# A change to a kernel

A Trainium2 kernel in raw Bass. Each change is traced through the code before it is run; then its result is given, and at the end why.

## The inputs

From the reference program:

~~~python
D_MODEL = 1024
BATCH = 1
SEQ = 2048
DEPTH = 1
DEC_BATCH = 8
DEC_SEQ = 4
PAST_LEN = 16384
PAGE_SIZE = 128
N_META = 16
W_A = D_MODEL // 2
W_B = D_MODEL - W_A
A_HEADS = 8
A_HEAD_DIM = W_A // A_HEADS
CONV_W = 4
RG_C = 8.0
B_HEADS = 4
B_DK = W_B // B_HEADS
B_DV = W_B // B_HEADS
CHUNK = 64
D_FF = 4 * D_MODEL
IN_COLS = 2 * W_A + 4 * W_B
EPS = 1e-6
F_MIN = 1e-30
kernel_name = "hymba_rglru_hgrn2_decoder_step"
_drawn_inputs = setup_inputs
def setup_inputs(seed: int = 0) -> dict:
    key = jax.random.key(seed)
    ks = jax.random.split(key, 24)
    nrm = jax.random.normal
    f32 = jnp.float32
    u_a = jax.random.uniform(ks[13], (DEPTH, W_A), f32, 0.9, 0.999)
    return {
        "x_prompt": nrm(ks[0], (BATCH, SEQ, D_MODEL), f32),
        "x_sample": nrm(ks[1], (DEC_BATCH, DEC_SEQ, D_MODEL), f32),
        "state_rglru_h": 0.5 * nrm(ks[2], (DEPTH, DEC_BATCH, W_A), f32),
        "state_rglru_conv": nrm(ks[3], (DEPTH, DEC_BATCH, CONV_W - 1, W_A), f32),
        "state_hgrn2": 0.3 * nrm(ks[4], (DEPTH, DEC_BATCH, B_HEADS, B_DK, B_DV), f32),
        "meta_tokens": nrm(ks[5], (N_META, D_MODEL), f32),
        "ln_mix": 1.0 + 0.02 * nrm(ks[6], (DEPTH, D_MODEL), f32),
        "w_in": nrm(ks[7], (DEPTH, D_MODEL, IN_COLS), f32) * D_MODEL ** -0.5,
        "conv_w": nrm(ks[8], (DEPTH, CONV_W, W_A), f32) * CONV_W ** -0.5,
        "conv_b": 0.02 * nrm(ks[9], (DEPTH, W_A), f32),
        "w_rg_a": nrm(ks[10], (DEPTH, A_HEADS, A_HEAD_DIM, A_HEAD_DIM), f32) * A_HEAD_DIM ** -0.5,
        "b_rg_a": 0.02 * nrm(ks[11], (DEPTH, A_HEADS, A_HEAD_DIM), f32),
        "w_rg_x": nrm(ks[12], (DEPTH, A_HEADS, A_HEAD_DIM, A_HEAD_DIM), f32) * A_HEAD_DIM ** -0.5,
        "b_rg_x": 0.02 * nrm(ks[14], (DEPTH, A_HEADS, A_HEAD_DIM), f32),
        "rg_lambda": jnp.log(u_a / (1.0 - u_a)),
        "hgrn_lb": 0.5 * nrm(ks[15], (DEPTH, W_B), f32),
        "hgrn_norm": 1.0 + 0.02 * nrm(ks[16], (DEPTH, B_DV), f32),
        "w_out": nrm(ks[17], (DEPTH, D_MODEL, D_MODEL), f32) * D_MODEL ** -0.5,
        "ln_mlp": 1.0 + 0.02 * nrm(ks[18], (DEPTH, D_MODEL), f32),
        "w_up": nrm(ks[19], (DEPTH, D_MODEL, D_FF), f32) * D_MODEL ** -0.5,
        "w_down": nrm(ks[20], (DEPTH, D_FF, D_MODEL), f32) * D_FF ** -0.5,
        "ln_final": 1.0 + 0.02 * nrm(ks[21], (D_MODEL,), f32),
    }
def setup_inputs(seed=0):
    import zlib
    import numpy as np
    out = dict(_drawn_inputs(seed))
    spreads = {}
    factors = {'meta_tokens': 4.618,
     'b_rg_a': 8.0,
     'b_rg_x': 8.0,
     'hgrn_norm': 6.452,
     'ln_mlp': 3.385,
     'ln_final': 2.757}
    for name, (base, spread) in spreads.items():
        noise = np.random.default_rng([zlib.crc32(name.encode()), seed]).standard_normal(out[name].shape)
        drawn = base * np.exp(spread * noise) if base else spread * noise
        out[name] = __import__('jax').numpy.asarray(drawn.astype(out[name].dtype))
    for name, factor in factors.items():
        out[name] = (out[name] * factor).astype(out[name].dtype)
    return out
~~~

## The kernel

This version passes the check below. Parts that the changes do not touch are left out, as marked.

~~~python
from contextlib import ExitStack
import numpy as np
import concourse.bass as bass
from concourse import mybir
F32 = mybir.dt.float32
F32R = mybir.dt.float32r
I32 = mybir.dt.int32
ALU = mybir.AluOpType
ACT = mybir.ActivationFunctionType
P = 128
DM = 1024
KB = DM // P
META, SEQ = 16, 2048
NSEQ, SLEN = 8, 4
NSMP = NSEQ * SLEN
HEADS = 4
CH = 128
LEVELS = 7
DIRECT = 6
BLK = 32
HALF = BLK // 2
TAPS = 4
FF_GROUPS = 4
GROUPS = 8
PAIRS = 4
PASSES = 3
HALVES = 28
STREAM = GROUPS * HALVES
# ... lines 29 to 35 stand in the diff
TH = [1024, META + SEQ - 1024 + NSMP]
NP = [1024, META + SEQ - 1024]
# ... lines 38 to 40 left out
TMAX = TH[1]
MW = [328, 352, 360]
# ... lines 43 to 51 left out
NCH = 8
V, G, XA, F, Q = range(5)
GA0, OUT0, MLP0 = 20, 24, 32
# ... lines 55 to 59 left out
FIRST_BLOCKS = 2
# ... lines 61 to 69 left out
X, Z, Y, V_ = range(4)
# ... lines 71 to 88 stand in the diff
    return PRODUCTS * (GROUPS * q + g) + k + 1
def up_no(q, g, i, j):
    return product_no(q, g, UP_SEQ[abreast(q, g)].index((i, j)))
def down_no(q, g, j, i):
    return product_no(q, g, UPS + len(ORDER) * j + ORDER.index(i))
def take_no(q, g, j, i):
    return len(ORDER) * (PAIRS * (GROUPS * q + g) + j) + ORDER.index(i) + 1
def act_no(q, g, j, name):
    seq = A_SEQ[abreast(q, g)]
    return len(seq) * (GROUPS * q + g) + seq.index((j, name)) + 1
def dve_no(q, g, j, name):
    seq = D_SEQ[abreast(q, g)]
    return len(seq) * (GROUPS * q + g) + seq.index((j, name)) + 1
# ... lines 102 to 104 left out
    at = h % HALVES
# ... lines 106 to 125 left out
    return sum(len(s_) for s_ in RIGHT_D[:q]) + RIGHT_D[q].index((name, kb)) + 1
# ... lines 127 to 136 left out
        first, blks = blks[:FIRST_BLOCKS], blks[FIRST_BLOCKS:]
        yield from ((blk, t) for t in range(NT[p]) for blk in first)
    yield from ((blk, t) for blk in blks for t in range(NT[p]))
# ... lines 140 to 147 left out
FT = 120
# ... lines 149 to 230 left out
    at, n = {}, 0
# ... lines 232 to 244 left out
def build(nc, ins, outs):
    (xT, wall, par_d, wra_d, wrx_d, h0_d, cs_d, ss_d, ident_d, mask_d, smask_d) = ins
# ... lines 247 to 249 left out
    up_sums = nc.dram_tensor("up_sums", [GROUPS, 4, 2, P, HW], F32, kind="Internal").ap()
    down_sums = nc.dram_tensor("down_sums", [GROUPS, 4, PAIRS, P, QW], F32, kind="Internal").ap()
    x1_d = nc.dram_tensor("x1_d", [KB, P, TH[0] + TH[1]], F32, kind="Internal").ap()
    bn_d = nc.dram_tensor("bn_d", [KB, P, MW[1]], F32, kind="Internal").ap()
    with ExitStack() as ctx:
        def sb(name, shape, dt=F32, stack=ctx):
            return stack.enter_context(nc.sbuf_tensor(name, shape, dt))
        def sem(name):
            return ctx.enter_context(nc.semaphore(name))
# ... lines 259 to 277 left out
        tmp = sb("tmp", [P, 2, 512])
# ... lines 279 to 300 left out
                xs = sb("xs", [P, KB, TMAX], stack=r2)
# ... lines 302 to 330 left out
        bank = [ctx.enter_context(nc.psum_tensor(f"bank{j}", [P, 512], F32)) for j in range(4)]
        aux = [ctx.enter_context(nc.psum_tensor(f"aux{j}", [P, 512], F32)) for j in range(4)]
        w_in = [sem("w_in0"), sem("w_in1")]
        w_split = sem("w_split")
# ... lines 335 to 340 stand in the diff
        bank_free = [sem(f"bank_free{j}") for j in range(4)]
# ... lines 342 to 388 left out
        h_act = sem("h_act")
        h_dve = sem("h_dve")
        product_done = sem("product_done")
        product_read = sem("product_read")
        basis = sem("basis")
        unmixed = sem("unmixed")
# ... lines 395 to 410 left out
        def blocks_of(g):
            group, e = divmod(g, 2)
            return MLP0 + 16 * group, PAIRS * e
        def up_source(g, i, j):
            b0, e = blocks_of(g)
# ... lines 416 to 420 left out
        def down_source(g, j, i):
            b0, e = blocks_of(g)
            if i in (1, 2):
                return wall[b0 + KB + j][:, P * e + QW * (i - 1):P * e + QW * i]
# ... lines 425 to 430 stand in the diff
        def unused_half(eng, h):
            if h < 4 or STREAM <= h < STREAM + 4:
                eng.wait_ge(unit_done, out_no(h // STREAM, KB - 2 + h % 4 // 2, 2) + 1)
# ... lines 434 to 437 left out
        def consumed(eng, p, n):
            if n < OUT0:
                eng.wait_ge(unit_done, unit_no(p, n, NT[p] - 1) + 1)
            else:
                eng.wait_ge(unit_done, out_no(p, n - OUT0, 2) + 1)
# ... lines 443 to 450 left out
        def quadrants(q, j):
            return acc(q, j, 0), acc(q, j, 1), acc(q, j + PAIRS, 0), acc(q, j + PAIRS, 1)
# ... lines 453 to 473 left out
        def operand(q, i, j):
            w = MW[q]
            at = 8 + 2 * i + j
            return dense_[:, at * w:(at + 1) * w], dense_[:, (14 + at) * w:(15 + at) * w]
        def hb(q, i):
            w = MW[q]
            if q == 0:
                return dense_f[:, (36 + i) * w:(37 + i) * w]
            return hb_late[:, i * w:(i + 1) * w]
# ... lines 483 to 496 left out
        def group_bank(q, s, b):
            if s == 0:
                return bank[b]
            a = AUX[(min(q, 1), "N2", 0)]
            return aux[(a + {X: 3, Z: 0, Y: 1, V_: 2}[b]) % 4]
# ... lines 502 to 529 left out
        def _(sync):
            def load(n):
                sync.dma_start(w_st[:, n % 2, :], wall[n]).then_inc(w_in[n % 2], 16)
            def load_half(h):
                q, at = divmod(h, STREAM)
                g, at = divmod(at, HALVES)
                dst = w_place(w_st, h)
# ... lines 537 to 543 stand in the diff
                    j, i = divmod(2 * (at - UPS) + d, len(ORDER))
                    sync.dma_start(dst[:, QW * d:QW * (d + 1)],
                                   down_source(g, j, ORDER[i])).then_inc(w_half[h % 4], 16)
            def keep(m, slot):
                sync.dma_start(kept_hi[m], w_hi[:, slot, :].bitcast(F32)).then_inc(w_kept[slot], 16)
# ... lines 549 to 577 left out
            for n in range(MLP0):
# ... lines 579 to 581 left out
                else:
                    for h in range(2):
                        load_half(2 * (n + 2 - MLP0) + h)
                keep(n, n % 2)
# ... lines 586 to 591 stand in the diff
            sync.wait_ge(x_ready, tile_no(1, NT[1] - 1, KB - 1))
# ... lines 593 to 627 left out
        def _(pool):
# ... lines 629 to 633 left out
            def split(n):
                slot = n % 2
                pool.wait_ge(w_split, n + 1)
                pool.tensor_tensor(w_lo[:, slot, :], w_st[:, slot, :], w_hi[:, slot, :].bitcast(F32),
                                   ALU.subtract).then_inc(w_ready, 1)
            def split_half(h):
# ... lines 640 to 672 stand in the diff
            def sum_steps(s, g0, g1):
                for back, make in enumerate((sum_copies, sum_low, sum_three, sum_four)):
                    if g0 <= s - back < g1:
                        make(s - back)
            pool.wait_ge(x_in[KB - 4], 16)
            c1, w1 = TILES[0][1]
            for b in range(0, KB, 2):
# ... lines 680 to 693 stand in the diff
                pool.wait_ge(x_sq, square_no(1, 0, b))
                if b > 1:
                    pool.wait_ge(x_acc, acc_no(1, 0, b) - 1)
                pool.tensor_tensor(rs[:, 0:th], rs[:, 0:th] if b > 1 else sq[0][:, 0:th], sq[b % 2][:, 0:th],
                                   ALU.add).then_inc(x_acc, 1)
            def reload(m, slot):
                pool.dma_start(w_hi[:, slot, :], kept_hi[m]).then_inc(w_again[slot], 16)
# ... lines 701 to 718 stand in the diff
        @block.tensor
        def _(pe):
# ... lines 721 to 725 left out
            def products(u, slot, hi, lo, c0, n, korder, js, ready=None, count=None):
                ps = bank[u % 4][:, 0:n]
                for j in js:
# ... lines 729 to 735 left out
                    mm = pe.matmul(ps, wl, xh, start=False, stop=(j == 7))
# ... lines 737 to 927 left out
            for p in range(2):
# ... lines 929 to 972 left out
                def up_product(q, g, k):
# ... lines 974 to 982 left out
                    elif g or q == 2:
                        last = {X: 2, Z: 4, Y: 3, V_: 6}[b]
                        pe.wait_ge(product_read, take_no(q if g else 1, (g - 1) % GROUPS, j + 2, last))
                    elif j == 0:
                        evacuated(pe, out_no(q, KB - 1, 2) - 3 + b)
# ... lines 988 to 994 stand in the diff
                    for kb in range(4):
                        if g == 0 and j == 0:
                            pe.wait_ge(r_dve, rd_no(q, f"lo{RIGHT[i]}", kb))
# ... lines 998 to 1025 stand in the diff
                            up_product(part, g, n)
                            if g == 0 and n == 1:
                                if part == 0:
                                    norm_sum(0, 2)
# ... lines 1030 to 1040 stand in the diff
                last_spread(t)
        @block.scalar
        def _(act):
# ... lines 1044 to 1058 left out
            def load_x(p, dst, b):
                x0 = TH[0] * p
                act.dma_start(dst[:, b, 0:TH[p]], xT[b, :, x0:x0 + TH[p]]).then_inc(x_in[b], 16)
# ... lines 1062 to 1070 left out
            def input_square(p, b):
                act.wait_ge(x_in[b], 16 * (2 * p + 1))
                if b >= 2:
                    act.wait_ge(x_acc, acc_no(p, 0, b - 2))
                fn(sq[b % 2][:, 0:TH[p]], xs[:, b, 0:TH[p]], ACT.Square).then_inc(x_sq, 1)
# ... lines 1076 to 1084 left out
            def turn(p, t, ns):
                c0, w = KEPT[p][t]
                act.wait_ge(unit_done, unit_no(p, OUT0 - 1, t) + 1)
                for n in ns:
# ... lines 1089 to 1094 left out
                    fn(a_hi[:, b, c0:c0 + w], xy[:, b, c0:c0 + w], ACT.Copy).then_inc(y_hi, 1)
            def final_square(q, j, i):
# ... lines 1097 to 1103 stand in the diff
                    act.wait_ge(f_sum, final_no(q, j, i) - depth)
                fn(f_square(q, n), acc(q, b + j, t), ACT.Square).then_inc(f_sq, 1)
# ... lines 1106 to 1109 left out
            def round_x(p, t, bs=range(KB)):
                c0, w = TILES[p][t]
                for b in bs:
                    act.wait_ge((x_in2 if t and not p else x_in)[b], 16 * (1 if t and not p else 2 * p + 1))
                    fn(a_hi[:, b, c0:c0 + w], xs[:, b, c0:c0 + w], ACT.Copy,
                       scale=col("ln_mix", b)).then_inc(x_hi, 1)
# ... lines 1116 to 1273 left out
            for p in range(2):
# ... lines 1275 to 1359 left out
                def front(q, g, j):
                    act.wait_ge(product_done, up_no(q, g, 1, j))
                    if g == 0 and q < 2:
                        act.wait_ge(b_sum, sum_no(q, KB - 1, 2))
                    fn(tmp[:, j, 0:MW[q]], group_bank(q, j, X)[:, 0:MW[q]], ACT.Copy, scale=-1.0).then_inc(h_act, 1)
                def step(out, in_, func, **kw):
                    fn(out, in_, func, **kw).then_inc(h_act, 1)
                def own(q, g, j, name):
                    act.wait_ge(h_act, act_no(q, g, j, name))
# ... lines 1369 to 1408 stand in the diff
                        round_half(h)
                def back_x1(q):
                    act.wait_ge(r_dve, rd_no(q, "lo6", 3))
# ... lines 1412 to 1456 left out
                def middle_root(t):
                    act.wait_ge(n_sum, t + 1)
                    fn(f_total(1, t), group_bank(2, 1, (V_, Y)[t])[:, 0:MW[1]], ACT.Sqrt, bias=eps[:, 0:1],
# ... lines 1460 to 1491 stand in the diff
                                right_all(2, "hi0")
                            elif at == 20:
# ... lines 1494 to 1504 stand in the diff
                    if p == 0 and 1 < m < KB - 1 and t == 0:
# ... lines 1506 to 1520 left out
                    if t > 1 - p:
                        part = 0 if m < 4 else 1 if m < 6 else 2
# ... lines 1523 to 1542 left out
                for part in ((0,), (1, 2))[p]:
                    for g in range(GROUPS):
                        if g == 0:
                            rest_of_right(part)
                        if g == 1 and part < 2:
                            back_x1(part)
                        if part == 0 and g == 5:
# ... lines 1550 to 1557 stand in the diff
                                act.dma_start(y_d[b, :, c0:c0 + MW[1]], acc(1, b, t)).then_inc(stored, 16)
# ... lines 1559 to 1572 stand in the diff
                last_roots(t)
# ... lines 1574 to 1576 left out
        def _(dve):
            tt, ts, stt = dve.tensor_tensor, dve.tensor_scalar, dve.scalar_tensor_tensor
# ... lines 1579 to 1655 left out
            def rest_of_x(p, t, bs=range(KB)):
                c0, w = TILES[p][t]
                for b in bs:
                    dve.wait_ge(x_hi, tile_no(p, t, b))
                    stt(a_lo[:, b, c0:c0 + w], xs[:, b, c0:c0 + w], col("ln_mix", b),
                        a_hi[:, b, c0:c0 + w].bitcast(F32), ALU.mult, ALU.subtract).then_inc(x_ready, 1)
# ... lines 1662 to 1887 left out
            for p in range(2):
# ... lines 1889 to 2045 left out
                        right_steps(1, ("lo0", 0), ("lo0", 3))
# ... lines 2047 to 2049 left out
                def step(ins):
                    ins.then_inc(h_dve, 1)
                def squared(q, g, j, name):
                    dve.wait_ge(h_act, act_no(q, g, j, name))
                def own(q, g, j, name):
                    dve.wait_ge(h_dve, dve_no(q, g, j, name))
                def low(q, i, j, src, sign=None):
                    hi, lo = operand(q, i, j)
                    if sign:
                        return stt(lo, src, sign, hi.bitcast(F32), ALU.mult, ALU.subtract)
                    return tt(lo, src, hi.bitcast(F32), ALU.subtract)
                def gather(q, g, j, i):
                    s_ = tmp[:, j, 0:MW[q]]
                    dve.wait_ge(product_done, up_no(q, g, i, j))
                    if i == 5:
                        squared(q, g, j, "s")
                    else:
                        own(q, g, j, {7: "sZ", 6: "sY"}[i])
                    step(tt(s_, s_, group_bank(q, j, BANK[i])[:, 0:MW[q]], ALU.subtract))
                def middle(q, g, j):
                    squared(q, g, j, "hi5")
# ... lines 2071 to 2107 stand in the diff
                               6: (x22, ALU.subtract), 2: (x11, ALU.add), 3: (x12, ALU.subtract),
                               4: (x21, ALU.add)}[i]
                    if i == 1 and g:
                        dve.wait_ge(product_read, take_no(q, g - 1, j, 4))
                    elif i in (5, 7, 6):
# ... lines 2113 to 2135 stand in the diff
                    elif q == 2:
                        dve.wait_ge(x1_back, 16 * 3 * KB)
                    for j in range(PAIRS):
                        x11, x12, x21, x22 = quadrants(q, j)
# ... lines 2140 to 2150 left out
                        right_steps(1, ("lo3", 0), ("lo3", 3))
# ... lines 2152 to 2154 left out
                    right_steps(q, ("lo5", 0), ("lo1", 3))
# ... lines 2156 to 2158 left out
                        right_steps(q, ("lo4", 0), ("lo4", 3))
# ... lines 2160 to 2162 left out
                    right_steps(q, ("t6", 0), ("lo6", 3))
# ... lines 2164 to 2190 left out
                def middle_out(n):
# ... lines 2192 to 2194 left out
                    stt(y, y, col("ln_final", b), f_total(1, t), ALU.mult, ALU.mult).then_inc(y_out, 1)
# ... lines 2196 to 2201 stand in the diff
                            next_norm(4 * (g - 2) + j)
                        elif (q, g) == (1, GROUPS - 1):
                            if j == 0:
                                dve.wait_ge(next_normed, 2 * KB)
                                right_steps(2, ("lo0", 0), ("lo0", 3))
                                right_steps(2, ("t3", 0), ("t3", 3))
                            elif j == 1:
                                right_steps(2, ("lo3", 0), ("lo3", 3))
# ... lines 2210 to 2218 stand in the diff
                            for i in range(4):
                                add_final(2, 4 * (j - 1) + i)
                for part in ((0,), (1, 2))[p]:
                    first_group(part)
# ... lines 2223 to 2234 stand in the diff
                dve.wait_ge(n_root, 2 + 2 - t)
# ... lines 2236 to 2270 left out
def kernel(x_prompt, x_sample, state_rglru_h, state_rglru_conv, state_hgrn2, meta_tokens, ln_mix, w_in, conv_w,
# ... lines 2272 to 2309 left out
    ins = [nc.dram_tensor(f"in_{n}", a.shape, mybir.dt.from_np(a.dtype), kind="ExternalInput").ap()
# ... lines 2311 to 2324 left out
~~~

## The check

Each version is built for the chip and then run in the instruction-level simulator with its race detector on. The run must end, and the outputs must be finite and agree with the reference within bounds. A version can fail by a data race, a semaphore race, a deadlock, NaN or inf, wrong values, a read of memory that it has not written, or a refusal by the build. The simulator fills memory that was never written with NaN and refuses most reads of bytes that still belong to an earlier tile. The race detector takes semaphore waits and drains, with what follows from them, as order. Queue order serves between TensorE's matmuls and transposes, except in the row-tile case below; on another engine it does not order a compute instruction's write after an earlier compute instruction's read, whatever the distance. It also counts as data races, when nothing orders them, two engines on one PSUM bank and 32-partition quadrant, reads included; two matmuls from different row tiles of one tiling mode into one bank and quadrant; and two Pool instructions in which different Q7 cores both read or both write the same 16 partitions, the cores being counted from each operand's start partition. A wait on an engine's compute instruction covers its earlier compute instructions. Most reads of SBUF or PSUM bytes last written under another tensor's name are refused, padding included.

## Change 1, to the kernel above

~~~diff
--- before.py
+++ after.py
@@ -29,7 +29,11 @@
 UPS, PRODUCTS = 14, 42
 QW = 2 * P
 HW = 4 * P
-EARLY_SUMS = 5
+EARLY_SUMS = 6
+LATE = 1
+DVE_SQUARES = 2
+X_LOADS = {15: (0, 1), 16: (2,), 18: (3,), 19: (4,), 21: (5,), 23: (6, 7)}
+X_SQUARES = {19: 0, 20: 1, 21: 2, 22: 3, 23: 4, 24: 5, 25: 6, 26: 7}
 EPS = 1e-6
 F_MIN = 1e-30
 QSCALE = float(P) ** -0.5
@@ -71,18 +75,23 @@
 BANK = {1: X, 5: Z, 7: Y, 6: V_, 2: X, 3: Y, 4: Z}
 OPENS = (1, 5, 7, 6)
 ORDER = [1, 5, 7, 6, 2, 3, 4]
+FIRST_DOWN = [(0, 4), (4, 6), (6, 7)]
 RIGHT = {1: 0, 6: 1, 7: 2, 5: 3, 2: 4, 3: 5, 4: 6}
 B11, T2, T3, T1, B21, B22, T4 = range(7)
 UP_SEQ = [[(i, j) for j in range(2) for i in ORDER],
           [(i, j) for i in ORDER[:4] for j in range(2)] + [(i, j) for j in range(2) for i in ORDER[4:]]]
-FRONT_A, MID_A = ["s"], ["r22", "q22", "hi5"]
-BACK_A = ["r11", "hi0", "q11", "hi3", "hi2", "r21", "hi4", "q21", "hi1", "hi6"]
-FRONT_D, MID_D = ["sZ", "sY", "sV"], ["lo5"]
-BACK_D = ["lo0", "c12", "r12", "t3", "t2", "c21", "lo3", "lo2", "t1", "lo1", "lo4", "t6", "lo6"]
-A_SEQ = [[(j, n) for j in range(2) for n in FRONT_A + MID_A + BACK_A],
-         [(j, n) for n in FRONT_A for j in range(2)] + [(j, n) for j in range(2) for n in MID_A + BACK_A]]
-D_SEQ = [[(j, n) for j in range(2) for n in FRONT_D + MID_D + BACK_D],
-         [(j, n) for n in FRONT_D for j in range(2)] + [(j, n) for j in range(2) for n in MID_D + BACK_D]]
+EARLY_A = ["r22", "q22", "hi5", "r11", "hi0", "q11", "hi3", "hi2", "r21"]
+REST_A = [["hi4", "q21", "hi1", "hi6"], ["hi1", "hi4", "q21", "hi6"]]
+FRONT_D = ["sZ", "sY", "sV"]
+REST_D = [["lo5", "lo0", "c12", "r12", "t3", "t2", "c21", "lo3", "lo2", "t1", "lo4", "lo1", "t6", "lo6"],
+          ["lo5", "lo0", "c12", "r12", "t3", "t2", "lo3", "c21", "lo2", "t1", "lo1", "lo4", "t6", "lo6"]]
+def _a_seq(fronts):
+    first, second = ([(0, "s"), (1, "s")], []) if fronts else ([(0, "s")], [(1, "s")])
+    return (first + [(0, n) for n in EARLY_A + REST_A[0][:2]] + second + [(0, n) for n in REST_A[0][2:]]
+            + [(1, n) for n in EARLY_A + REST_A[1]])
+A_SEQ = [_a_seq(False), _a_seq(True)]
+D_SEQ = [[(j, n) for j in range(2) for n in FRONT_D + REST_D[j]],
+         [(j, n) for n in FRONT_D for j in range(2)] + [(j, n) for j in range(2) for n in REST_D[j]]]
 def abreast(q, g):
     return int(g == 0)
 def product_no(q, g, k):
@@ -335,6 +344,7 @@
         w_ready = sem("w_ready")
         w_half = [sem(f"w_half{j}") for j in range(4)]
         summed = [sem(f"summed{g}") for g in range(GROUPS)]
+        copied = [sem(f"copied{g}") for g in range(GROUPS)]
         w_kept = [sem("w_kept0"), sem("w_kept1")]
         w_again = [sem("w_again0"), sem("w_again1")]
         unit_done = sem("unit_done")
@@ -425,6 +435,19 @@
             if i == 4:
                 return wall[b0 + KB + PAIRS + j][:, P * e + QW:P * e + 2 * QW]
             return down_sums[g, {5: 0, 6: 1, 7: 2, 3: 3}[i], j]
+        def flat(a):
+            return a.rearrange("q p c -> (q p) c")
+        def sum_sources(g):
+            b0, e = blocks_of(g)
+            top = flat(wall[b0 + e:b0 + e + 2])
+            low = flat(wall[b0 + e + 2:b0 + e + 4])
+            dtop = flat(wall[b0 + KB:b0 + KB + PAIRS])[:, P * e:P * e + 2 * QW]
+            dlow = flat(wall[b0 + KB + PAIRS:b0 + 2 * KB])[:, P * e:P * e + 2 * QW]
+            return (up_sums, HW, top, low), (down_sums, QW, dtop, dlow)
+        def sum_copy(eng, g, n):
+            sums, w, a1, a2 = sum_sources(g)[n // 4]
+            src = (a2[:, 0:w], a1[:, 0:w], a1[:, 0:w], a1[:, w:2 * w])[n % 4]
+            eng.dma_start(flat(sums[g, (0, 2, 1, 3)[n % 4]]), src).then_inc(copied[g], 16)
         def w_place(w, h):
             at = h % 4
             return w[:, at // 2, HW * (at % 2):HW * (at % 2 + 1)]
@@ -537,7 +560,7 @@
                 if at < UPS:
                     i, j = UP_SEQ[abreast(q, g)][at]
                     if q == 0 and at == 0:
-                        sync.wait_ge(summed[g], 16 * 16)
+                        sync.wait_ge(summed[g], 16 * 8)
                     sync.dma_start(dst, up_source(g, i, j)).then_inc(w_half[h % 4], 16)
                     return
                 for d in range(2):
@@ -586,6 +609,10 @@
             for h in range(4, STREAM):
                 sync.wait_ge(w_ready, MLP0 + h - 3)
                 load_half(h)
+                for g in range(EARLY_SUMS, GROUPS):
+                    n = h - 2 * HALVES * (g - EARLY_SUMS) - 6
+                    if n % 2 == 0 and 0 <= n < 16:
+                        sum_copy(sync, g, n // 2)
             sync.wait_ge(product_done, product_no(0, GROUPS - 1, UPS - 1))
             load_small(1)
             sync.wait_ge(x_acc, acc_no(1, 0, KB - 1))
@@ -640,33 +667,21 @@
                 pool.wait_ge(w_split, MLP0 + h + 1)
                 pool.tensor_tensor(w_place(w_lo, h), w_place(w_st, h), w_place(w_hi, h).bitcast(F32),
                                    ALU.subtract).then_inc(w_ready, 1)
-            def flat(a):
-                return a.rearrange("q p c -> (q p) c")
             def sum_copies(g):
-                b0, e = blocks_of(g)
-                top, low = flat(wall[b0 + e:b0 + e + 2]), flat(wall[b0 + e + 2:b0 + e + 4])
-                dtop = flat(wall[b0 + KB:b0 + KB + PAIRS])[:, P * e:P * e + 2 * QW]
-                dlow = flat(wall[b0 + KB + PAIRS:b0 + 2 * KB])[:, P * e:P * e + 2 * QW]
-                for sums, w, a1, a2 in ((up_sums, HW, top, low), (down_sums, QW, dtop, dlow)):
-                    pool.dma_start(flat(sums[g, 0]), a2[:, 0:w]).then_inc(summed[g], 16)
-                    pool.dma_start(flat(sums[g, 2]), a1[:, 0:w]).then_inc(summed[g], 16)
-                    pool.dma_start(flat(sums[g, 1]), a1[:, 0:w]).then_inc(summed[g], 16)
-                    pool.dma_start(flat(sums[g, 3]), a1[:, w:2 * w]).then_inc(summed[g], 16)
+                for n in range(8):
+                    sum_copy(pool, g, n)
             def sum_low(g):
-                b0, e = blocks_of(g)
-                low = flat(wall[b0 + e + 2:b0 + e + 4])
-                dlow = flat(wall[b0 + KB + PAIRS:b0 + 2 * KB])[:, P * e:P * e + 2 * QW]
-                pool.wait_ge(summed[g], 16 * 8)
-                for sums, w, a2 in ((up_sums, HW, low), (down_sums, QW, dlow)):
+                pool.wait_ge(copied[g], 16 * 8)
+                for sums, w, a1, a2 in sum_sources(g):
                     pool.dma_start(flat(sums[g, 0]), a2[:, w:2 * w], accum_op=ALU.add).then_inc(summed[g], 16)
                     pool.dma_start(flat(sums[g, 2]), a2[:, 0:w], accum_op=ALU.add).then_inc(summed[g], 16)
             def sum_three(g):
-                pool.wait_ge(summed[g], 16 * 12)
+                pool.wait_ge(summed[g], 16 * 4)
                 for sums in (up_sums, down_sums):
                     pool.dma_start(flat(sums[g, 1]), flat(sums[g, 0]), accum_op=ALU.add,
                                    max_dma_last_dim=4096).then_inc(summed[g], 16)
             def sum_four(g):
-                pool.wait_ge(summed[g], 16 * 14)
+                pool.wait_ge(summed[g], 16 * 6)
                 for sums in (up_sums, down_sums):
                     pool.dma_start(flat(sums[g, 3]), flat(sums[g, 1]), accum_op=ALU.add,
                                    max_dma_last_dim=4096).then_inc(summed[g], 16)
@@ -680,14 +695,16 @@
                 pool.dma_start(xs[:, b, c1:c1 + w1], xT[b, :, c1:c1 + w1]).then_inc(x_in2[b], 16)
             pool.wait_ge(consts, 1)
             for s in range(EARLY_SUMS + 3):
-                pool.wait_ge(w_ready, 2 + 3 * s)
+                pool.wait_ge(w_ready, 2 + 11 * s // 4)
                 sum_steps(s, 0, EARLY_SUMS)
             pool.wait_ge(w_ready, OUT0 + 2)
             for n in range(OUT0 + 2, MLP0):
                 split(n)
             for h in range(STREAM):
-                if h % HALVES == UPS + 4:
-                    sum_steps(EARLY_SUMS + h // HALVES, EARLY_SUMS, GROUPS)
+                for g in range(EARLY_SUMS, GROUPS):
+                    for at, add in ((2, sum_low), (3, sum_three), (4, sum_four)):
+                        if h == HALVES * (2 * (g - EARLY_SUMS)) + 14 * at:
+                            add(g)
                 split_half(h)
             def add_input_square(b):
                 th = TH[1]
@@ -701,18 +718,19 @@
                 pool.dma_start(w_lo[:, slot, :], kept_lo[m]).then_inc(w_again[slot], 16)
             pool.wait_ge(w_ready, MLP0 + STREAM)
             pool.memset(q_flat[:, :], 0.0).then_inc(q_spread, 1)
-            for n in range(MLP0):
-                if n < 2:
-                    pool.wait_ge(w_kept[n], 32 * (MLP0 // 2))
-                    pool.wait_ge(product_done, down_no(0, GROUPS - 1, PAIRS - 1, ORDER[2]) if n == 0
-                                 else down_no(0, GROUPS - 1, PAIRS - 1, ORDER[-1]))
-                else:
-                    consumed(pool, 1, n - 2)
-                if n == 1:
-                    reload(n, n % 2)
-                    for b in range(1, KB):
-                        add_input_square(b)
-                    continue
+            squares = iter(range(1 + DVE_SQUARES, KB))
+            add_input_square(next(squares))
+            pool.wait_ge(w_kept[0], 32 * (MLP0 // 2))
+            pool.wait_ge(product_done, down_no(0, GROUPS - 1, PAIRS - 1, ORDER[2]))
+            reload(0, 0)
+            add_input_square(next(squares))
+            pool.wait_ge(w_kept[1], 32 * (MLP0 // 2))
+            pool.wait_ge(product_done, down_no(0, GROUPS - 1, PAIRS - 1, ORDER[-1]))
+            reload(1, 1)
+            for b in squares:
+                add_input_square(b)
+            for n in range(2, MLP0):
+                consumed(pool, 1, n - 2)
                 reload(n, n % 2)
             for h in range(STREAM, 3 * STREAM):
                 split_half(h)
@@ -988,7 +1006,7 @@
                     else:
                         a = AUX[(q, "N2", 0)]
                         drained(pe, {X: a - 1, Z: a, Y: a + 1, V_: a + 2}[b])
-                    if q == 2 and g == 1 and j and i in (6, 7):
+                    if q == 2 and g == LATE + 1 and j and i in (6, 7):
                         pe.wait_ge(n_root, 1 if i == 6 else 2)
                     half_split(h)
                     ps = group_bank(q, j, b)[:, 0:MW[q]]
@@ -998,28 +1016,29 @@
                         mm = three(ps, h, P * kb, *right(q, RIGHT[i], kb), kb == 0 and i in OPENS,
                                    kb == 3 and i not in (1, 5, 7))
                     mm.then_inc(product_done, 1)
-                def down_product(q, g, d):
+                def down_product(q, g, d, kbs):
                     j, n = divmod(d, len(ORDER))
                     i = ORDER[n]
                     h = half_no(q, g, UPS + d // 2)
                     b = BANK[i]
-                    if i in OPENS:
+                    if 0 not in kbs:
+                        pass
+                    elif i in OPENS:
                         if j >= 2:
                             pe.wait_ge(product_read, take_no(q, g, j - 2, {X: 2, Z: 4, Y: 3, V_: 6}[b]))
-                        elif b == X:
-                            pe.wait_ge(h_act, act_no(q, g, j, "r11"))
                         else:
-                            pe.wait_ge(h_dve, dve_no(q, g, j, {Z: "c21", Y: "c12", V_: "sV"}[b]))
+                            pe.wait_ge(h_dve, dve_no(q, g, j, {X: "t3", Z: "lo6", Y: "lo2", V_: "t6"}[b]))
                     else:
                         pe.wait_ge(product_read, take_no(q, g, j, {2: 1, 3: 7, 4: 5}[i]))
                     half_split(h)
                     ps = group_bank(q, j % 2, b)[:, 0:MW[q]]
-                    for kb in range(2):
+                    for kb in kbs:
                         if j == 0:
                             pe.wait_ge(h_dve, dve_no(q, g, kb, f"lo{RIGHT[i]}"))
                         mm = three(ps, h, QW * (d % 2) + P * kb, *operand(q, RIGHT[i], kb), kb == 0 and i in OPENS,
                                    kb == 1 and i not in (1, 5, 7))
-                    mm.then_inc(product_done, 1)
+                    if 1 in kbs:
+                        mm.then_inc(product_done, 1)
                 for part in ((0,), (1, 2))[p]:
                     for g in range(GROUPS):
                         for n in range(UPS):
@@ -1030,11 +1049,15 @@
                                 elif part == 1:
                                     norm_sum(1, 1)
                                     norm_sum(1, 2)
-                            if part == 2 and g == 1 and n == 4:
+                            if part == 2 and g == LATE + 1 and n == 4:
                                 for t in range(2):
                                     middle_sum(t)
-                        for n in range(PRODUCTS - UPS):
-                            down_product(part, g, n)
+                        for first, last in FIRST_DOWN:
+                            for kb in range(2):
+                                for n in range(first, last):
+                                    down_product(part, g, n, (kb,))
+                        for n in range(len(ORDER), PRODUCTS - UPS):
+                            down_product(part, g, n, (0, 1))
             for t in (1, 0):
                 last_sum(t)
             for t in (1, 0):
@@ -1097,7 +1120,10 @@
                 b, t = LAST[i]
                 n = 4 * j + i
                 depth = (3, 3, 7)[q]
-                act.wait_ge(product_read, take_no(q, GROUPS - 1, j, (6, 2, 3, 4)[i]))
+                if q < 2:
+                    act.wait_ge(unmixed, 2 * (PAIRS * q + j + 1))
+                else:
+                    act.wait_ge(product_read, take_no(q, GROUPS - 1, j, (6, 2, 3, 4)[i]))
                 if q == 2 and n == 0:
                     act.wait_ge(stored, 16 * 3 * KB)
                 if n >= depth:
@@ -1369,40 +1395,40 @@
                 def ripe(q, g, j, name):
                     act.wait_ge(h_dve, dve_no(q, g, j, name))
                 def middle(q, g, j):
-                    w = MW[q]
+                    h22 = hb(q, 2)
                     ripe(q, g, j, "sV")
-                    if j:
-                        ripe(q, g, 0, "t6")
-                    h22 = hb(q, 2)
-                    step(h22, tmp[:, j, 0:w], ACT.Relu)
+                    step(h22, tmp[:, j, 0:MW[q]], ACT.Relu)
                     own(q, g, j, "r22")
                     step(h22, h22, ACT.Square)
                     own(q, g, j, "q22")
                     step(operand(q, B22, j)[0], h22, ACT.Copy, scale=-1.0)
                 def first_quarter(q, g, j):
-                    h11 = hb(q, 0)
+                    h11 = group_bank(q, j, X)[:, 0:MW[q]]
                     act.wait_ge(product_done, up_no(q, g, 2, j))
-                    step(h11, group_bank(q, j, X)[:, 0:MW[q]], ACT.Relu)
+                    step(h11, h11, ACT.Relu)
                     own(q, g, j, "r11")
                     step(operand(q, B11, j)[0], h11, ACT.Square)
-                    step(h11, h11, ACT.Square)
+                    step(hb(q, 0), h11, ACT.Square)
                 def differences(q, g, j):
                     ripe(q, g, j, "t3")
-                    step(operand(q, T1, j)[0], hb(q, 0), ACT.Copy)
+                    step(operand(q, T1, j)[0], hb(q, 1), ACT.Copy)
                     ripe(q, g, j, "t2")
-                    step(operand(q, T3, j)[0], hb(q, 1), ACT.Copy)
+                    step(operand(q, T3, j)[0], group_bank(q, j, Y)[:, 0:MW[q]], ACT.Copy)
                 def last_quarter(q, g, j):
-                    h21 = hb(q, 3)
+                    h21 = group_bank(q, j, Z)[:, 0:MW[q]]
                     ripe(q, g, j, "c21")
                     step(h21, h21, ACT.Relu)
+                def last_square(q, g, j):
+                    h21 = group_bank(q, j, Z)[:, 0:MW[q]]
                     own(q, g, j, "r21")
                     step(operand(q, B21, j)[0], h21, ACT.Square)
-                    step(h21, h21, ACT.Square)
+                    step(hb(q, 3), h21, ACT.Square)
+                def second(q, g, j):
                     ripe(q, g, j, "t1")
-                    step(operand(q, T2, j)[0], hb(q, 2), ACT.Copy)
+                    step(operand(q, T2, j)[0], group_bank(q, j, V_)[:, 0:MW[q]], ACT.Copy)
                 def fourth(q, g, j):
                     ripe(q, g, j, "t6")
-                    step(operand(q, T4, j)[0], hb(q, 3), ACT.Copy)
+                    step(operand(q, T4, j)[0], group_bank(q, j, Z)[:, 0:MW[q]], ACT.Copy)
                 def next_half(q, g, at):
                     h = half_no(q, g, at) + 4
                     if h < (3 * STREAM if q else STREAM):
@@ -1460,32 +1486,50 @@
                        scale=1.0 / DM).then_inc(n_root, 1)
                 def up_stage(q, g):
                     special = abreast(q, g)
-                    for j in range(2):
-                        k0 = 7 * j
-                        if not special:
-                            front(q, g, j)
-                            for k in range(4):
-                                next_half(q, g, k0 + k)
-                        middle(q, g, j)
-                        first_quarter(q, g, j)
-                        at = (8 + 3 * j) if special else k0 + 4
-                        next_half(q, g, at)
-                        next_half(q, g, at + 1)
-                        differences(q, g, j)
-                        next_half(q, g, at + 2)
-                        last_quarter(q, g, j)
-                        if j:
-                            next_half(q, g, UPS)
-                        fourth(q, g, j)
-                        if q == 2 and g == 1 and j == 0:
-                            for t in range(2):
-                                middle_root(t)
+                    if not special:
+                        front(q, g, 0)
+                        for k in range(4):
+                            next_half(q, g, k)
+                    middle(q, g, 0)
+                    first_quarter(q, g, 0)
+                    for k in (8, 9, 10) if special else (4, 5, 6):
+                        next_half(q, g, k)
+                    differences(q, g, 0)
+                    last_quarter(q, g, 0)
+                    last_square(q, g, 0)
+                    if not special:
+                        front(q, g, 1)
+                        next_half(q, g, 7)
+                    second(q, g, 0)
+                    fourth(q, g, 0)
+                    if q == 2 and g == LATE + 1:
+                        for t in range(2):
+                            middle_root(t)
+                    if not special:
+                        for k in (8, 9, 10):
+                            next_half(q, g, k)
+                    middle(q, g, 1)
+                    next_half(q, g, 11)
+                    first_quarter(q, g, 1)
+                    next_half(q, g, 12)
+                    differences(q, g, 1)
+                    next_half(q, g, 13)
+                    last_quarter(q, g, 1)
+                    second(q, g, 1)
+                    last_square(q, g, 1)
+                    next_half(q, g, UPS)
+                    fourth(q, g, 1)
                 def final_squares(q, j):
                     for i in range(4):
                         final_square(q, j, i)
                 def down_stage(q, g):
                     for at in range(UPS + 1, HALVES):
                         next_half(q, g, at)
+                        if (q, g) == (0, GROUPS - 1):
+                            for b in X_LOADS.get(at, ()):
+                                load_x(1, xs, b)
+                            if at in X_SQUARES:
+                                input_square(1, X_SQUARES[at])
                         if (q, g) == (1, GROUPS - 1):
                             if at == 16:
                                 act.wait_ge(next_normed, 2 * KB)
@@ -1494,11 +1538,11 @@
                                 right_all(2, "hi3")
                             elif at == 24:
                                 right_all(2, "hi2")
-                        elif (q, g) == (2, 0) and at in (18, 22, 25):
+                        elif (q, g) == (2, LATE) and at in (18, 22, 25):
                             final_squares(1, (at - 18) // 3)
                         elif (q, g) == (2, GROUPS - 1) and at in (19, 23, 27):
                             final_squares(2, (at - 19) // 4)
-                    if (q, g) == (2, 0):
+                    if (q, g) == (2, LATE):
                         final_squares(1, PAIRS - 1)
                 for n, (m, t) in enumerate(OUT_UNITS[p]):
                     c0, w = OUT_TILES[p][t]
@@ -1550,8 +1594,8 @@
                             act.wait_ge(left_normed, KB)
                             for b in range(KB):
                                 act.dma_start(bn_d[b], xy[:, b, LEFT:TH[0]]).then_inc(left_kept, 16)
-                        if part == 2 and g in (2, 3):
-                            t = g - 2
+                        if part == 2 and g in (LATE + 2, LATE + 3):
+                            t = g - LATE - 2
                             for b in range(KB):
                                 act.wait_ge(y_out, KB + KB * t + b + 1)
                                 c0 = LEFT if t == 0 else TH[0]
@@ -1559,14 +1603,12 @@
                         up_stage(part, g)
                         if g == GROUPS - 1 and part == 0:
                             act.wait_ge(product_done, product_no(0, GROUPS - 1, UPS - 1))
-                            for b in range(KB):
-                                load_x(1, xs, b)
                         down_stage(part, g)
                     if part == 0:
                         for b in range(KB):
-                            input_square(1, b)
-                        act.wait_ge(product_done, product_no(0, GROUPS - 1, PRODUCTS - 1))
-                        round_x(1, 0)
+                            if b < 4:
+                                act.wait_ge(product_done, down_no(0, GROUPS - 1, PAIRS - 1, ORDER[3 + b]))
+                            round_x(1, 0, [b])
                     elif part == 2:
                         final_squares(2, PAIRS - 1)
             for t in (1, 0):
@@ -2071,37 +2113,54 @@
                     step(low(q, B22, j, hb(q, 2), -1.0))
                 def quarters(q, g, j):
                     w = MW[q]
-                    h11, h12, h22, h21 = (hb(q, i) for i in range(4))
+                    h11, t3_, h22, h21 = (hb(q, i) for i in range(4))
+                    y_, z_, v_ = (group_bank(q, j, b)[:, 0:w] for b in (Y, Z, V_))
                     s_ = tmp[:, j, 0:w]
+                    def c21():
+                        dve.wait_ge(product_done, up_no(q, g, 4, j))
+                        step(tt(z_, z_, s_, ALU.add))
+                    def lo3():
+                        squared(q, g, j, "hi3")
+                        step(low(q, T1, j, t3_))
+                    def lo1():
+                        squared(q, g, j, "hi1")
+                        step(low(q, T2, j, v_))
+                    def lo4():
+                        squared(q, g, j, "q21")
+                        step(low(q, B21, j, h21))
                     squared(q, g, j, "q11")
                     step(low(q, B11, j, h11))
                     dve.wait_ge(product_done, up_no(q, g, 3, j))
-                    step(stt(h12, group_bank(q, j, Y)[:, 0:w], -1.0, s_, ALU.mult, ALU.subtract))
+                    step(stt(t3_, y_, -1.0, s_, ALU.mult, ALU.subtract))
                     own(q, g, j, "c12")
-                    step(stt(h12, h12, 0.0, h12, ALU.max, ALU.mult))
+                    step(stt(y_, t3_, 0.0, t3_, ALU.max, ALU.mult))
                     own(q, g, j, "r12")
-                    step(tt(h11, h11, h12, ALU.subtract))
-                    step(tt(h12, h22, h12, ALU.subtract))
-                    dve.wait_ge(product_done, up_no(q, g, 4, j))
-                    step(tt(h21, group_bank(q, j, Z)[:, 0:w], s_, ALU.add))
-                    squared(q, g, j, "hi3")
-                    step(low(q, T1, j, h11))
+                    step(tt(t3_, h11, y_, ALU.subtract))
+                    step(tt(y_, h22, y_, ALU.subtract))
+                    if j:
+                        lo3()
+                        c21()
+                    else:
+                        c21()
+                        lo3()
                     squared(q, g, j, "hi2")
-                    step(low(q, T3, j, h12))
-                    own(q, g, j, "lo3")
-                    step(stt(h22, h22, -1.0, h11, ALU.mult, ALU.subtract))
+                    step(low(q, T3, j, y_))
+                    own(q, g, j, "t3")
+                    step(stt(v_, h22, -1.0, t3_, ALU.mult, ALU.subtract))
                     if j:
                         take(q, g, 0, 1)
-                    squared(q, g, j, "q21")
-                    squared(q, g, j, "hi1")
-                    step(low(q, T2, j, h22))
-                    step(low(q, B21, j, h21))
+                        lo1()
+                        lo4()
+                        take(q, g, 0, 5)
+                    else:
+                        lo4()
+                        lo1()
+                    own(q, g, j, "t1")
+                    step(tt(z_, h21, v_, ALU.add))
                     if j:
-                        take(q, g, 0, 5)
                         take(q, g, 0, 7)
-                    step(tt(h21, h21, h22, ALU.add))
                     squared(q, g, j, "hi6")
-                    step(low(q, T4, j, h21))
+                    step(low(q, T4, j, z_))
                 def take(q, g, j, i):
                     x11, x12, x21, x22 = quadrants(q, j)
                     dst, op = {1: (x22, ALU.subtract), 5: (x22, ALU.subtract), 7: (x22, ALU.subtract),
@@ -2113,23 +2172,36 @@
                         dve.wait_ge(product_read, take_no(q, g, j, i) - 1)
                     dve.wait_ge(product_done, down_no(q, g, j, i))
                     tt(dst, dst, group_bank(q, j % 2, BANK[i])[:, 0:MW[q]], op).then_inc(product_read, 1)
+                def unmix(q, j):
+                    x11, x12, x21, x22 = quadrants(q, j)
+                    dve.wait_ge(product_read, take_no(q, GROUPS - 1, j, 4))
+                    tt(x12, x12, x22, ALU.subtract).then_inc(unmixed, 1)
+                    tt(x21, x21, x22, ALU.add).then_inc(unmixed, 1)
                 def takes(q, g, j):
                     x11, x12, x21, x22 = quadrants(q, j)
+                    next_x = (q, g, j) == (0, GROUPS - 1, PAIRS - 1)
                     if j:
                         for i in (1, 5, 7):
                             take(q, g, j, i)
                     take(q, g, j, 6)
-                    if g == GROUPS - 1:
+                    if q == 2 and g == GROUPS - 1:
                         n = 2 * (PAIRS * q + j)
                         dve.wait_ge(product_read, take_no(q, g, j, 6))
                         tt(x12, x12, x22, ALU.subtract).then_inc(unmixed, 1)
                         tt(x21, x21, x22, ALU.add).then_inc(unmixed, 1)
                         take(q, g, j, 2)
                         dve.wait_ge(unmixed, n + 2)
-                    else:
-                        take(q, g, j, 2)
-                    take(q, g, j, 3)
-                    take(q, g, j, 4)
+                        take(q, g, j, 3)
+                        take(q, g, j, 4)
+                        return
+                    for b, i in enumerate((2, 3, 4)):
+                        if next_x:
+                            rest_of_x(1, 0, [b])
+                        take(q, g, j, i)
+                    if next_x:
+                        rest_of_x(1, 0, range(3, KB))
+                    if q == 0 and g == GROUPS - 1:
+                        unmix(q, j)
                 def to_basis(q):
                     if q == 1:
                         dve.wait_ge(old_in[2], 16 * KB)
@@ -2196,6 +2268,9 @@
                 def down_stage(q, g):
                     for j in range(PAIRS):
                         takes(q, g, j)
+                        if (q, g, j) == (0, GROUPS - 1, 2):
+                            for b in range(1, 1 + DVE_SQUARES):
+                                add_square(1, 0, b, 0, TH[1])
                         if q == 0 and g in (2, 3):
                             left_norm(4 * (g - 2) + j)
                         elif q == 1 and 2 <= g < 6:
@@ -2210,9 +2285,11 @@
                             elif j == 2:
                                 right_steps(2, ("t2", 0), ("lo2", 3))
                         elif (q, g) == (2, 0):
+                            unmix(1, j)
+                        elif (q, g) == (2, LATE):
                             for i in range(4):
                                 add_final(1, 4 * j + i)
-                        elif (q, g) == (2, 1):
+                        elif (q, g) == (2, LATE + 1):
                             for i in range(4):
                                 middle_out(4 * j + i)
                         elif (q, g) == (2, GROUPS - 1) and j:
@@ -2223,12 +2300,10 @@
                     down_stage(part, 0)
                     for g in range(1, GROUPS):
                         up_stage(part, g)
-                        if (part, g) == (2, 1):
+                        if (part, g) == (2, LATE + 1):
                             for t in range(2):
                                 middle_inverse(t)
                         down_stage(part, g)
-                    if part == 0:
-                        rest_of_x(1, 0)
             for n in (12, 13):
                 add_final(2, n)
             def last_inverse(t):
~~~

### Trace

1. Hunks in order.
 - Constants: EARLY_SUMS 5→6, LATE=1, DVE_SQUARES=2, load and square schedules.
 - FIRST_DOWN, new A_SEQ/D_SEQ.
 - `copied[g]` semaphores, `sum_sources`, `sum_copy`. The sync engine copies for groups 6 and 7, waiting at 16*8.
 - Pool: adds moved, waits renumbered, squares interleaved with reloads.
 - PE: `down_product` takes kbs, with new bank-open waits.
 - ACT: `final_square` wait on `unmixed`; h11, h12, h21 and T2 scratch moved into PSUM banks X, Y, Z, V_; `up_stage` reordered; x loads and squares moved into the last down stage; `round_x` waits per b.
 - DVE: `quarters`, `unmix`, `takes`, `add_square` for b=1,2, final work shifted by LATE.

2. Sums. Group 6: n = h-6, even, 0..14, so sync copies at h=6,8..20, eight of them. Group 7: h=62..76. Pool adds: group 6 at h=28, 42, 56; group 7 at 84, 98, 112. `copied` reaches 128 and `sum_low` waits for 16*8. `summed` goes 4, then 6, then 8 increments, and the waits are 16*4, 16*6, 16*8. Each wait needs everything issued so far, so no partial count passes. Groups 6 and 7 are first loaded at h=168 and 196. Early steps: s=0..8 makes `sum_four(5)` at s=8, where w_ready is 24, below OUT0+2=26. The order (0,2,1,3) with sources a2, a1, a1, a1 high equals the removed code. These are plain copies on the sync queue; the accumulates stay on Pool, as the Trainium skill's DMA page requires.

3. Sequence numbers. ACT, ordinary group, j=0: s, r22 q22 hi5, r11 hi0 q11, hi3 hi2, r21, hi4 q21, then (1,s), hi1, hi6. j=1 calls `second` before `last_square`: hi1, hi4, q21, hi6. Both match A_SEQ. DVE j=0: c21, lo3, lo2, t1, lo4, lo1, t6, lo6; j=1: lo3, c21, lo2, t1, lo1, lo4, t6, lo6. Both match D_SEQ.

4. Does any DVE instruction now read two PSUM tensors, which the Trainium skill's PSUM page says reads the second as zeros? c21: z_, s_. c12: y_, s_. r12: t3_, t3_, both SBUF. t3: h11, y_. t2: h22, y_. t1: h22, t3_. t6: h21, v_. Lows: at most one PSUM src, with an SBUF hi. Never two, and the PSUM writes are F32. Values: T1=h11-r12, T3=h22-r12, T2=-h22-T1, T4=h21+T2, as before.

5. Bank reopening for down products. X opens on t3; lo0 before it waited q11, after both ACT squares of X. Y opens on lo2, the last read of y_. V_ opens on t6, after hi1, lo1 and the t6 read. Z opens on lo6, its last reader. Inside the stage ACT reads Y only after t2, and DVE touches Y next after hi2. t6 overwrites Z after lo4 waited q21. v_ is written at t1, long after sV, which ACT waited for before q11. No two engines meet on one bank.

6. Shared scratch across j. hb2 is rewritten by r22 of j=1, and the old `ripe(q, g, 0, "t6")` is gone. But `fourth(q, g, 0)` runs earlier on ACT and holds that same ripe t6. hb0: ACT passed ripe t3. hb3: ripe t6. hb1: DVE's own t1 precedes the next c12. tmp[:,1] is rewritten by `front` after ACT's ripe c21 of the previous group. Question: t3 reads y_ and t2 writes y_ with no wait between. The removed pair read and wrote h12 in the same way in the passing version; the move to PSUM changes the memory, not the order. This stays a small doubt.

7. PE kb split. n=0..3 run kb 0, then kb 1, in different banks X, Z, Y, V_, each with its own start. product_done rises only at kb 1, in the order n=0,1,2,3, so counts keep their meaning. n=4,5 then wait takes 1 and 7, n=6 waits take 5. DVE issues take 1 after t1 of j=1; PE needs lo6 of j=0 and lo0 of j=1, both past. Take 5 needs lo3, take 7 needs lo2, both past. ACT `next_half(UPS)` waits for n=1; that needs half 14, rounded at k=10, and kb 0 of half 15, rounded at k=11. No cycle.

8. ACT `front(q, g, 1)` waits product 7, whose half was rounded at k=3. k=8,9,10 come after `fourth(0)`; products 8..10 use halves rounded at k=4,5,6. In g==2 of part 2, i=7 and 6 wait n_root, produced by `middle_root` after `fourth(0)`, before anything needing product 9. Closed.

9. Last group of part 0. Square 2 (at=21) waits the first x_acc from DVE, after takes j=2. Those need products to d=20, half 24, rounded at=20: available. Square 4 waits DVE's b=2. Square 5 waits Pool b=3, after the splits end; half 27 was rounded at 23. Square 6 waits Pool b=4, behind product d=23, which needs takes j=1 only. Square 7 waits b=5, behind product d=27, which needs take 5 of j=3, before any `rest_of_x`. Then `round_x` feeds DVE. No cycle. Slot 0's last half is 25, ending at d=23=ORDER[2], so `reload(0, 0)` is safe. x_acc is ordered DVE b=1,2, then Pool from 3 by acc_no-1; the body of `add_square` is left out. rs is now written before the final products; its placement is left out.

10. `round_x` b=0,1,2 before all products. The a_hi/a_lo placement is left out. If they lie end to end at the base of dense_, then in 328-column slots a_lo b=0 is 26.1 on (T3, finished), b=1 is 29.4 on (T1 and B21, product 2), b=2 is 32.7 to 33.8 for a tile near 360 (B22, product 3), b=3 reaches slot 35 (T4, product 4). The waits ORDER[3+b] = 6, 2, 3, 4 fit exactly.

11. unmixed: part 0 gives 2..8, part 1 (now in (2,0)) 10..16, part 2 starts at n=16. `final_square` waits 2*(4q+j+1), agreeing. `unmix` waits take 4, which follows 6 and 3; additions commute. Final work in (2,1) reads after (2,0). `final_squares(1, j)` at 18, 22, 25 needs products d≤23, which need only takes j≤1. Stores at g=3,4 follow `middle_out` at g=2.

12. Weighing: no printed line gives a fault. The riskiest new access is the early overwrite by `round_x`/`rest_of_x` of operands still used, closed by `down_no(0, GROUPS - 1, PAIRS - 1, ORDER[3 + b])` on the assumed layout. Next come rs aliasing and the y_ pair of step 6; any of these would be a data race. The forecast is a pass.

Verdict before the run: it passes the check (chance of passing: 75 in 100).

### Result

The version passed the check. It also gave the right result on a Trainium2 chip.

## Why change 1 passed

A near version was refused by the build:

~~~text
AssertionError: scalar_tensor_tensor: in0 and in1 cannot both be in PSUM; an instruction reads at most one non-scalar input from PSUM (copy one to SBUF first)
  line 1617, in build: @block.vector
  line 2298, in _: first_group(part)
  line 2238, in first_group: quarters(q, 0, 0)
  line 2135, in quarters: step(stt(h12, h12, 0.0, h12, ALU.max, ALU.mult))
~~~

From that version to this one (the hunks that bear on the fault; 7 others are left out):

~~~diff
--- before.py
+++ after.py
@@ -1395,5 +1396,5 @@
                     act.wait_ge(h_dve, dve_no(q, g, j, name))
                 def middle(q, g, j):
-                    h22 = group_bank(q, j, V_)[:, 0:MW[q]]
+                    h22 = hb(q, 2)
                     ripe(q, g, j, "sV")
                     step(h22, tmp[:, j, 0:MW[q]], ACT.Relu)
@@ -1408,10 +1409,10 @@
                     own(q, g, j, "r11")
                     step(operand(q, B11, j)[0], h11, ACT.Square)
-                    step(h11, h11, ACT.Square)
+                    step(hb(q, 0), h11, ACT.Square)
                 def differences(q, g, j):
                     ripe(q, g, j, "t3")
-                    step(operand(q, T1, j)[0], hb(q, 0), ACT.Copy)
+                    step(operand(q, T1, j)[0], hb(q, 1), ACT.Copy)
                     ripe(q, g, j, "t2")
-                    step(operand(q, T3, j)[0], hb(q, 1), ACT.Copy)
+                    step(operand(q, T3, j)[0], group_bank(q, j, Y)[:, 0:MW[q]], ACT.Copy)
                 def last_quarter(q, g, j):
                     h21 = group_bank(q, j, Z)[:, 0:MW[q]]
@@ -1422,11 +1423,11 @@
                     own(q, g, j, "r21")
                     step(operand(q, B21, j)[0], h21, ACT.Square)
-                    step(h21, h21, ACT.Square)
+                    step(hb(q, 3), h21, ACT.Square)
                 def second(q, g, j):
                     ripe(q, g, j, "t1")
-                    step(operand(q, T2, j)[0], hb(q, 2), ACT.Copy)
+                    step(operand(q, T2, j)[0], group_bank(q, j, V_)[:, 0:MW[q]], ACT.Copy)
                 def fourth(q, g, j):
                     ripe(q, g, j, "t6")
-                    step(operand(q, T4, j)[0], hb(q, 3), ACT.Copy)
+                    step(operand(q, T4, j)[0], group_bank(q, j, Z)[:, 0:MW[q]], ACT.Copy)
                 def next_half(q, g, at):
                     h = half_no(q, g, at) + 4
@@ -2110,13 +2111,13 @@
                 def middle(q, g, j):
                     squared(q, g, j, "hi5")
-                    step(low(q, B22, j, group_bank(q, j, V_)[:, 0:MW[q]], -1.0))
+                    step(low(q, B22, j, hb(q, 2), -1.0))
                 def quarters(q, g, j):
                     w = MW[q]
-                    h11, h12, h21, h22 = (group_bank(q, j, b)[:, 0:w] for b in (X, Y, Z, V_))
-                    t3_, t2_, t1_, t6_ = (hb(q, i) for i in range(4))
+                    h11, t3_, h22, h21 = (hb(q, i) for i in range(4))
+                    y_, z_, v_ = (group_bank(q, j, b)[:, 0:w] for b in (Y, Z, V_))
                     s_ = tmp[:, j, 0:w]
                     def c21():
                         dve.wait_ge(product_done, up_no(q, g, 4, j))
-                        step(tt(h21, h21, s_, ALU.add))
+                        step(tt(z_, z_, s_, ALU.add))
                     def lo3():
                         squared(q, g, j, "hi3")
@@ -2131,10 +2132,10 @@
                     step(low(q, B11, j, h11))
                     dve.wait_ge(product_done, up_no(q, g, 3, j))
-                    step(stt(h12, h12, -1.0, s_, ALU.mult, ALU.subtract))
+                    step(stt(t3_, y_, -1.0, s_, ALU.mult, ALU.subtract))
                     own(q, g, j, "c12")
-                    step(stt(h12, h12, 0.0, h12, ALU.max, ALU.mult))
+                    step(stt(y_, t3_, 0.0, t3_, ALU.max, ALU.mult))
                     own(q, g, j, "r12")
-                    step(tt(t3_, h11, h12, ALU.subtract))
-                    step(tt(t2_, h22, h12, ALU.subtract))
+                    step(tt(t3_, h11, y_, ALU.subtract))
+                    step(tt(y_, h22, y_, ALU.subtract))
                     if j:
                         lo3()
@@ -2144,7 +2145,7 @@
                         lo3()
                     squared(q, g, j, "hi2")
-                    step(low(q, T3, j, t2_))
+                    step(low(q, T3, j, y_))
                     own(q, g, j, "t3")
-                    step(stt(t1_, h22, -1.0, t3_, ALU.mult, ALU.subtract))
+                    step(stt(v_, h22, -1.0, t3_, ALU.mult, ALU.subtract))
                     if j:
                         take(q, g, 0, 1)
~~~

The easiest place to break was `quarters`, where scratch values moved from SBUF into the group's PSUM banks. A Vector instruction may take only one tensor input from PSUM. The Trainium skill's PSUM page states this, and the build asserts it.

The passing code keeps to it by placement. `t3_` is `hb(q, 1)`, so `stt(y_, t3_, 0.0, t3_, ALU.max, ALU.mult)` reads SBUF twice and only writes bank Y. ACT puts the first square in `hb(q, 0)` and `h22` stays in `hb(q, 2)`, so `tt(t3_, h11, y_, ALU.subtract)` and `tt(y_, h22, y_, ALU.subtract)` each read one PSUM tensor. `tt(z_, h21, v_, ALU.add)` has `h21` in `hb(q, 3)`.

The near version bound `h11, h12, h21, h22` all to banks. The message names `stt(h12, h12, 0.0, h12, ALU.max, ALU.mult)`, whose in0 and in1 are the same PSUM tensor. Its `tt(t3_, h11, h12, ALU.subtract)` and `tt(t2_, h22, h12, ALU.subtract)` break the same rule, but the build stopped earlier, so they were not reached.

By the skill page the chip would read the second PSUM input as zeros without an error; the near version on a chip is not run.

The trace in hindsight. The forecast was right. Step 4 decided it: it listed the sources of each `quarters` instruction and found at most one in PSUM.
Step 9 is false in "which needs takes j=1 only": the TensorE queue before d=23 holds d=18, 19 and 20, which wait for takes 1, 7 and 5 of j=2. Step 11 is false in "which need only takes j≤1", for the same reason. Neither makes a cycle.
Step 10 rested on a guessed layout, and step 9 on the unprinted `add_square` and the placement of rs. The pass shows no race reported there, without confirming the layout. The doubt of step 6, t3 reading `y_` before t2 writes it, stood in the earlier kernel through `h12`; the detector reports neither.

To carry over. When Vector scratch moves from SBUF to PSUM, list the memory of both tensor inputs of every instruction that reads it, including one that names the same tensor twice, and allow at most one in PSUM.
